# A change to a kernel

A Trainium2 kernel in raw Bass. Each change is traced through the code before it is run; then its result is given, and at the end why.

## The inputs

From the reference program:

~~~python
D_MODEL = 1024
BATCH = 1
SEQ = 512
DEPTH = 1
A_HEADS = 8
A_HEAD_DIM = 64
A_WIDTH = A_HEADS * A_HEAD_DIM
MOBA_BLOCK = 256
MOBA_TOPK = 3
MOBA_QCHUNK = 32
ROPE_THETA = 10000.0
B_HEADS = 4
B_HEAD_DIM = 128
B_WIDTH = B_HEADS * B_HEAD_DIM
MLSTM_CHUNK = 64
CONV_WIDTH = 4
D_FF = ((8 * D_MODEL + 3 * 256 - 1) // (3 * 256)) * 256
NORM_EPS = 1e-6
IN_SIZES = [A_WIDTH, A_WIDTH, A_WIDTH,
            2 * B_WIDTH,
            B_WIDTH, B_WIDTH,
            B_HEADS, B_HEADS,
            D_MODEL, D_MODEL]
IN_WIDTH = sum(IN_SIZES)
IN_SPLITS = [int(s) for s in np.cumsum(IN_SIZES)[:-1]]
CHUNK = 64
QBLK = 128
A_QBLK = CHUNK
HEAD_DIM = 64
A_DIM = A_HEADS * HEAD_DIM
IDX_HEADS = 8
IDX_DIM = 64
TOPK_MAX = 256
B_HEADS_2 = 8
B_DIM = B_HEADS_2 * HEAD_DIM
C_HEADS = 4
C_HEAD_DIM = 128
C_DIM = C_HEADS * C_HEAD_DIM
N_MEM = 256
N_BRANCH = 3
D_FF_2 = ((8 * D_MODEL // 3 + 255) // 256) * 256
REL_BUCKETS = 32
REL_MAX_DIST = 128
EPS = 1e-6
N_IN = sum(SPLIT_SIZES)
def setup_inputs(seed=0):
    out = dict(first_inputs(seed))
    for name, value in second_inputs(seed + 1).items():
        if name != "x":
            out[name + "_2"] = value
    return out
def setup_inputs(seed=0):
    import zlib
    import numpy as np
    out = dict(_drawn_inputs(seed))
    spreads = {}
    factors = {'b_igate': 64.0,
     'mlstm_norm_g': 3.429,
     'b_gate_2': 8.0,
     'g_mem_2': 8.0,
     'g_mix_post_2': 3.449,
     'g_ffn_pre_2': 3.342,
     'g_ffn_post_2': 16.196,
     'rel_bias_2': 4.226}
    for name, (base, spread) in spreads.items():
        noise = np.random.default_rng([zlib.crc32(name.encode()), seed]).standard_normal(out[name].shape)
        drawn = base * np.exp(spread * noise) if base else spread * noise
        out[name] = __import__('jax').numpy.asarray(drawn.astype(out[name].dtype))
    for name, factor in factors.items():
        out[name] = (out[name] * factor).astype(out[name].dtype)
    return out
~~~

## The kernel

This version passes the check below. Parts that the changes do not touch are left out, as marked.

~~~python
from contextlib import ExitStack, contextmanager
from itertools import product
import numpy as np
import concourse.bass as bass
from concourse import mybir
from concourse.alu_op_type import AluOpType as ALU
F32 = mybir.dt.float32
F32R = mybir.dt.float32r
BF16 = mybir.dt.bfloat16
ACT = mybir.ActivationFunctionType
AX = mybir.AxisListType
P = 128
T = 512
QT = T // P
DM = 1024
KT = DM // P
# ... lines 17 to 19 left out
NHA, DA = 8, 64
NHB, DB = 4, 128
# ... lines 22 to 28 left out
R = 3
AHEAD = R - 1
# ... lines 31 to 36 left out
FIRST = {}
UNITS = 0
for _name, _n in STAGES:
    FIRST[_name] = UNITS
    UNITS += _n
VEC = {}
# ... lines 43 to 47 left out
NVEC = _c
TAB = {}
# ... lines 50 to 64 left out
    def step(self, ins):
        self.mark(ins)
        self.eng.wait_ge(self.sem, self.value())
# ... lines 68 to 70 left out
def repeat(eng, n, body):
    starts = [t.value() for t, _ in body]
    with eng.Fori(0, n) as i:
        for (t, per), s in zip(body, starts):
            t.base, t.local = i * per + s, 0
        yield i
    for (t, per), s in zip(body, starts):
        assert t.local == per, (t.sem, t.local, per)
        t.base, t.local = s + n * per, 0
def build(nc, stream, xT, memT, vecs, tabs, relb, outT):
    with ExitStack() as ctx, ExitStack() as work:
# ... lines 82 to 91 left out
        K = 1024
        w_raw = fixed("w_raw", [P, R, DM], F32)
        w_hi = fixed("w_hi", [P, R, DM], F32R)
        w_lo = fixed("w_lo", [P, R, DM], F32R)
        u_hi = fixed("u_hi", [P, KT, T], F32R)
        o3 = at("o3", [P, KT, T], F32, place[0] - KT * T * 4)
        u_lo = fixed("u_lo", [P, KT, T], F32R)
        um_lo = at("um_lo", [P, KT, MEM], F32R, place[0] - KT * MEM * 4)
        hT = fixed("hT", [P, KT, T], F32)
# ... lines 101 to 111 left out
        acol = fixed("acol", [P, QT * NHB], F32)
        arena = (place[0] + 63) // 64 * 64
        ident = kept[:, TAB["ident"]:TAB["ident"] + P]
        ones = kept[:, TAB["ones"]:TAB["ones"] + P]
        negtri = kept[:, TAB["negtri"]:TAB["negtri"] + P]
        negones = kept[:, TAB["negones"]:TAB["negones"] + P]
        before = kept[:, TAB["before"]:TAB["before"] + P]
        upto = kept[:, TAB["upto"]:TAB["upto"] + P]
        def ar(name, shape, dt, kib):
            return at(name, shape, dt, arena + int(kib * K))
        tmp = [ar(f"tmp{i}", [P, T], F32, 99 + 2 * i) for i in range(6)]
# ... lines 123 to 134 left out
        m1_hi = ar("m1_hi", [P, KT, T], F32R, 56)
        m1_lo = ar("m1_lo", [P, KT, T], F32R, 72)
        g1a = [ar(f"g1a{k}", [P, T], F32, (80 if k < 4 else 82) + 2 * k) for k in range(KT)]
        g1b = [ar(f"g1b{k}", [P, T], F32, 40 + 2 * k) for k in range(KT)]
        rows = ar("rows", [4, 8, T], F32, 56)
        em = [ar(f"em{i}", [P, T], F32, 72 + 2 * i) for i in range(4)]
# ... lines 141 to 143 left out
        sin = ar("sin", [P, T], F32, 92)
        rotated = [tmp[4], tmp[5]]
        spread = [at("spread0", [P, 2, T], F32, mk_at), at("spread1", [P, 2, T], F32, mv_at)]
# ... lines 147 to 149 left out
        bk = ar("bk", [P, 4, T], F32, 8)
        bv = ar("bv", [P, QT, T], F32, 16)
        y2b_hi = ar("y2b_hi", [P, 4, T], F32R, 0)
        y2b_lo = ar("y2b_lo", [P, 4, T], F32R, 8)
        aq = ar("aq", [P, 4, T], F32, 24)
        ak = ar("ak", [P, 4, T], F32, 32)
# ... lines 156 to 170 left out
        bias = ar("bias", [P, NHA, T], F32, 83)
        st = [ar(f"st{i}", [P, T], F32, 64 + 2 * i) for i in range(4)]
        m2_hi = ar("m2_hi", [P, KT, T], F32R, 83)
        m2_lo = ar("m2_lo", [P, KT, T], F32R, 64)
        g2b = ar("g2b", [P, KT, T], F32, 64)
        o2 = ar("o2", [P, KT, T], F32, 0)
# ... lines 177 to 179 left out
        sticks = [tmp[0], tmp[1], at("stick2", [P, T], F32, mv_at), at("stick3", [P, T], F32, mv_at + 2 * K)]
# ... lines 181 to 190 left out
        ps = ctx.enter_context(nc.psum_tensor("ps", [P, 8, T], F32))
# ... lines 192 to 202 left out
        lo_ready = sem("lo_ready")
        w_used = sem("w_used")
        bank_free = [sem(f"bank_free{b}") for b in range(8)]
        loads = {n: sem(f"ld_{n}") for n in ("x0", "x1", "x2", "x3", "mem", "vec", "kept", "masks", "rope", "bias_in", "g1", "g2", "bias", "ikdup",
# ... lines 207 to 212 left out
        def named(n):
            if n not in nsem:
                nsem[n] = sem(n)
            return nsem[n]
        out_done = sem("out_done")
        NORMS = ["n_mix", "n_ffn", "n_mem", "n_fin", "n_mix2", "n_post2", "n_ffn2", "n_fpost2"]
# ... lines 219 to 227 stand in the diff
        def of_attention(name, kind, value):
# ... lines 229 to 231 left out
        C_STEPS = [(h, t) for h in range(NHB) for t in range(QT)]
# ... lines 233 to 242 stand in the diff
        @block.sync
        def _(sp):
            for k in range(0, KT, 2):
                sp.dma_start(hT[:, k:k + 2], xT[:, k:k + 2]).then_inc(loads[f"x{k // 2}"], 16)
            sp.dma_start(vec[:], vecs).then_inc(loads["vec"], 16)
            sp.dma_start(kept[:], tabs[:, 0:KEPT]).then_inc(loads["kept"], 16)
# ... lines 249 to 270 left out
        def _(pool):
# ... lines 272 to 275 left out
            def ring(first, last):
                start = -(-first // R)
                turns = last // R - start
                for t in range(first, start * R):
                    low_part(t % R, t + 1)
                with pool.Fori(start, start + turns) as i:
                    for slot in range(R):
# ... lines 283 to 295 stand in the diff
                    if i % 2:
# ... lines 297 to 301 left out
        def _(pe):
            uses = [Tally(pe, bank_free[b]) for b in range(8)]
            mine = Tally(pe, pe_step)
            def acquire(b):
                v = uses[b].value()
                if not (isinstance(v, int) and v == 0):
                    pe.wait_ge(bank_free[b], v)
                uses[b].use()
            def split_mm(out, wh, wl, xh, xl, start, stop):
                pe.matmul(out, wh, xh, start=start, stop=False)
                pe.matmul(out, wh, xl, start=False, stop=False)
                return pe.matmul(out, wl, xh, start=False, stop=stop)
            def tile_unit(t, slot, b, xh, xl, n=T):
                pe.wait_ge(lo_ready, t + 1)
                acquire(b)
                for k in range(KT):
                    c = slice(k * P, k * P + P)
# ... lines 319 to 342 stand in the diff
                for k in range(2 * (q % 4), 2 * (q % 4) + 2):
                    c = slice(k * P, k * P + P)
                    m = split_mm(ps[:, b, :], w_hi[:, t % R, c], w_lo[:, t % R, c], u_hi[:, k], u_lo[:, k],
                                 k == 0, k == KT - 1)
                if q % 4 == 3:
                    m.then_inc(w_used, 1)
# ... lines 349 to 368 left out
            def tiles(name, n, xh, xl, cols=T, ready=None):
# ... lines 370 to 372 left out
                for j in range(2 if ready else 0, n):
                    tile_unit(u + j, (u + j) % R, j % 2, xh, xl, cols)
# ... lines 375 to 385 stand in the diff
                        for j in range(turn):
                            tile_unit(i * turn + (u + turn + j), (u + j) % R, j % 2, xh, xl)
                for j in range(turns * turn, n):
                    tile_unit(u + j, (u + j) % R, j % 2, xh, xl)
# ... lines 390 to 421 left out
            def norm(name, n, b=2):
                acquire(b)
                pe.wait_ge(*of_norm(name, "add", KT - 1))
                pe.matmul(ps[:, b, 0:n], ones, tmp_acc(name), start=True, stop=True).then_inc(named("norm_ms"), 1)
# ... lines 426 to 429 left out
            def softmax_attention(name, steps, head_q, head_k, keys, values, extra, out_of, opens, ready, between,
# ... lines 431 to 435 left out
                for g in range(turns + 2):
# ... lines 437 to 451 left out
                    if g >= 2:
# ... lines 453 to 459 left out
                        for e, kb in sorted(product(range(2), range(nb)), key=lambda x: x[::-1] if two_heads else x):
# ... lines 461 to 464 left out
                            if kb == nb - 1:
# ... lines 466 to 472 stand in the diff
                            settle([4, 5])
# ... lines 474 to 506 left out
            tokens("va", [2, 3, 4, 5], u_hi, u_lo)
# ... lines 508 to 521 stand in the diff
            for h in range(NHB):
# ... lines 523 to 555 left out
            for j in range(8):
                if j == 1:
# ... lines 558 to 565 stand in the diff
            for j in range(4):
# ... lines 567 to 569 left out
                if j == 0:
                    pe.wait_ge(*of_norm("n_mem", "lo", KT))
# ... lines 572 to 611 left out
            turns = len(B_STEPS) // 2
# ... lines 613 to 630 stand in the diff
# ... lines 631 to 635 left out
# ... lines 636 to 646 stand in the diff
# ... lines 647 to 666 left out
            with repeat(pe, 4, [(uses[b], 2) for b in range(4)]) as i:
                for j, kind in enumerate("ggaggc"):
                    t, slot = i * 6 + (u + j), (u + j) % R
                    if kind == "g":
# ... lines 671 to 679 stand in the diff
# ... lines 680 to 695 left out
            with pe.Fori(0, 2) as i:
                for j in range(R):
                    def moving_a(k2, j=j):
# ... lines 699 to 708 stand in the diff
# ... lines 709 to 730 left out
        def _(act):
# ... lines 732 to 741 left out
            def feed_after(t):
                if t + AHEAD < UNITS:
                    feed(t + AHEAD, (t + AHEAD) % R, (t + AHEAD) // R)
# ... lines 745 to 751 left out
            def square(name, src, n, k):
                if k == 0:
                    own.step(act.activation(tmp[2][:, 0:n], src(k), ACT.Square))
                    act.sem_inc(named("norm_sq"), 1)
                else:
# ... lines 757 to 767 stand in the diff
            def norm_hi(name, dst, n):
                for k in range(KT):
                    norm_hi_tile(name, dst, n, k)
            def norm_hi_tile(name, dst, n, k):
                act.wait_ge(*of_norm(name, "u", k + 1))
                act.activation(dst[:, k], scaled[k % 4][:, 0:n], ACT.Copy).then_inc(named("norm_hi"), 1)
# ... lines 774 to 871 left out
            for j in range(8):
# ... lines 873 to 881 left out
                if j == 6:
                    act.wait_ge(named("rows_done"), 1)
                    act.dma_start(m_rows.rearrange("(h r m) -> h r m", h=NHB, r=2), rows[:, 5:7, :])\
                       .then_inc(loads["m_rows"], 16)
            def spread_rows(h):
# ... lines 887 to 892 stand in the diff
            act.wait_ge(loads["g1"], 16)
            act.dma_start(g_rep.rearrange("(p m) -> p m", p=P),
                          g_one.rearrange("(a m) -> a m", a=1).broadcast_to([P, NHA * 640])).then_inc(loads["g2"], 16)
# ... lines 896 to 906 left out
            for j in range(8):
# ... lines 908 to 912 left out
                if j >= 2:
                    act.wait_ge(named("rope_done"), j - 1)
                own.step(act.activation(tmp[j % 2][:, :], ps[:, j % 2, :], ACT.Copy,
                                        scale=DA ** -0.5 if j < 4 else 1.0))
                act.sem_inc(bank_free[j % 2], 1)
                act.sem_inc(named("rope_in"), 1)
# ... lines 919 to 959 stand in the diff
# ... lines 960 to 1095 left out
            for s, (t, h) in enumerate(I_STEPS):
# ... lines 1097 to 1103 left out
                own.step(act.activation(tmp[2 + s % 2][:, 0:KEYS[t]], ps[:, 2 + s % 4, 0:KEYS[t]], ACT.Relu,
                                        scale=DA ** -0.5))
                act.sem_inc(bank_free[2 + s % 4], 1)
# ... lines 1107 to 1110 left out
            softmax_act("mem", C_STEPS, [MEM] * QT, False, head_end, y2c_hi, "bk")
# ... lines 1112 to 1117 stand in the diff
                        w = T - B_STEPS[s][1] * P
                        act.wait_ge(named("sb_abs"), s + 1)
# ... lines 1120 to 1139 stand in the diff
                        w = T - B_STEPS[j][1] * P
# ... lines 1141 to 1148 stand in the diff
            act.wait_ge(named("sb_y"), 4)
# ... lines 1150 to 1162 stand in the diff
                feed_after(FIRST["down2b"] + j)
            act.wait_ge(*of_norm("n_fpost2", "add", 3))
            for n in range(4):
                act.wait_ge(named("n_fpost2_src"), 4 + n + 1)
                if n >= 2:
                    act.wait_ge(*of_norm("n_fpost2", "add", 3 + n - 1))
# ... lines 1169 to 1182 left out
        def _(dve):
            own = Tally(dve, dve_step)
            step = own.step
            def v(name, k):
                return vec[:, VEC[name] + k:VEC[name] + k + 1]
# ... lines 1188 to 1213 left out
            def raw_low(name, gain, k):
                dve.wait_ge(*of_norm(name, "hi", k + 1))
                dve.scalar_tensor_tensor(out=u_lo[:, k], in0=hT[:, k], scalar=v(gain, k), in1=u_hi[:, k].bitcast(F32),
                                         op0=ALU.mult, op1=ALU.subtract).then_inc(named("norm_lo"), 1)
# ... lines 1218 to 1313 left out
                    dve.sem_inc(named("rows_done"), 1)
# ... lines 1315 to 1319 left out
            silu(7)
# ... lines 1321 to 1336 stand in the diff
                                              op0=ALU.mult, op1=ALU.mult))
                step(dve.tensor_tensor(tmp[5][:, :], tmp[4][:, :], sob[:, h, :], ALU.mult))
                dve.sem_inc(named("ml_y"), 1)
            def head_low(h):
                dve.wait_ge(named("yb_hi"), h + 1)
# ... lines 1342 to 1363 stand in the diff
                    step(dve.tensor_tensor(em[2 + i % 2][:, 0:n], ps[:, 2 + i % 2, 0:n], w[:, 0:n], ALU.mult))
                    dve.sem_inc(bank_free[2 + i % 2], 1)
                    dve.sem_inc(named("ml_sc"), 1)
                    if i == 1 and h >= 1:
# ... lines 1368 to 1373 stand in the diff
                step(dve.scalar_tensor_tensor(out=tmp[1][:, :], in0=ps[:, 5, :], scalar=-1.0, in1=tmp[1][:, :],
                                              op0=ALU.mult, op1=ALU.max))
                dve.sem_inc(bank_free[5], 1)
                step(dve.reciprocal(tmp[1][:, :], tmp[1][:, :]))
                step(dve.tensor_tensor(tmp[2][:, :], ps[:, 4, :], tmp[1][:, :], ALU.mult))
                dve.sem_inc(bank_free[4], 1)
                dve.sem_inc(named("ml_h"), 1)
# ... lines 1381 to 1388 stand in the diff
            def split_up(acc, hi, lo):
                step(dve.tensor_scalar(hi, acc, 1.0, None, ALU.mult))
                step(dve.tensor_tensor(lo, acc, hi.bitcast(F32), ALU.subtract))
            for j in range(8):
                dve.wait_ge(w_used, FIRST["up1"] + j + 1)
# ... lines 1394 to 1403 left out
                        dve.sem_inc(named("m1_lo_done"), 1)
            def merge_dve():
# ... lines 1406 to 1416 left out
                with repeat(dve, 4, [(own, 12), (made, 4)]) as i:
                    for br in range(2):
# ... lines 1419 to 1422 left out
                        for g in range(2):
# ... lines 1424 to 1426 left out
                            before_it = g2b[:, bass.ds(i * 2 + g, 1)] if br == 0 else acc
                            step(dve.tensor_tensor(acc, before_it, tmp[4][:, :].unsqueeze(1), ALU.add))
                            dve.sem_inc(named("merge2_gused"), 1)
                    for g in range(2):
                        split_up(tmp[2 + g][:, :].unsqueeze(1), m2_hi[:, bass.ds(i * 2 + g, 1)],
                                 m2_lo[:, bass.ds(i * 2 + g, 1)])
# ... lines 1433 to 1440 stand in the diff
                    add_square("n_ffn", T, j - 1)
            raw_low("n_ffn", "ffn", KT - 1)
            add_square("n_ffn", T, KT - 1)
            def ffn_dve(name, gain):
# ... lines 1445 to 1470 stand in the diff
                if n < 3:
                    dve.wait_ge(named(name), n + 1)
                else:
                    dve.wait_ge(w_used, FIRST[name] + 11)
# ... lines 1475 to 1525 left out
            for g in range(turns + 3):
                if g < turns:
# ... lines 1528 to 1534 stand in the diff
                            dve.wait_ge(named("sb_e"), s - 3)
                        step(dve.tensor_scalar(sp[:, 0:w], z, 0.0, None, ALU.max))
                        dve.scalar_tensor_tensor(out=st[e][:, 0:w], in0=sp[:, 0:w], scalar=-2.0, in1=z,
                                                 op0=ALU.mult, op1=ALU.add).then_inc(named("sb_abs"), 1)
                if g >= 3:
                    h, i = B_STEPS[2 * (g - 3)]
# ... lines 1541 to 1549 stand in the diff
                        j = 2 * g + e
# ... lines 1551 to 1564 left out
            dve.wait_ge(loads["bias"], 16)
            softmax_dve("dsa", A_STEPS, KEYS, True, pair_end, y2a_hi, y2a_lo, "gate2b", lambda k: g2b[:, k])
# ... lines 1567 to 1594 stand in the diff
                step(dve.tensor_copy(o3[:, k], ps[:, 2 + k, :]))
                dve.sem_inc(bank_free[2 + k], 1)
# ... lines 1597 to 1651 left out
    parts = []
# ... lines 1653 to 1676 left out
        "gate1a": [k_tiles(cols(w1, 3592, DM))], "gate1b": [k_tiles(cols(w1, 3592 + DM, DM))],
        "up1": [x[j:j + 1] for j in range(4) for x in (up_tiles(a["w_proj_b"][0]), up_tiles(a["w_proj_a"][0]))],
        "out1": [k_tiles(a["w_out"][0])], "ffn1": [ffn(gu)],
# ... lines 1680 to 1684 left out
        "ak": [k_tiles(cols(w2, 512, 512))],
# ... lines 1686 to 1688 left out
        "out2": [k_tiles(a["w_out_2"][0])], "ffn2": [ffn(gu2)],
# ... lines 1690 to 1693 left out
        assert sum(len(x) for x in s[name]) == n, name
# ... lines 1695 to 1697 left out
    rows = np.zeros((P, NVEC), np.float32)
# ... lines 1699 to 1733 left out
    put("sin", np.tile(np.sin(ang), (4, 1)))
# ... lines 1735 to 1763 left out
~~~

## The check

Each version is built for the chip and then run in the instruction-level simulator with its race detector on. The run must end, and the outputs must be finite and agree with the reference within bounds. A version can fail by a data race, a semaphore race, a deadlock, NaN or inf, wrong values, a read of memory that it has not written, or a refusal by the build. The simulator fills memory that was never written with NaN and refuses most reads of bytes that still belong to an earlier tile. The race detector takes semaphore waits and drains, with what follows from them, as order. Queue order serves between TensorE's matmuls and transposes, except in the row-tile case below; on another engine it does not order a compute instruction's write after an earlier compute instruction's read, whatever the distance. It also counts as data races, when nothing orders them, two engines on one PSUM bank and 32-partition quadrant, reads included; two matmuls from different row tiles of one tiling mode into one bank and quadrant; and two Pool instructions in which different Q7 cores both read or both write the same 16 partitions, the cores being counted from each operand's start partition. A wait on an engine's compute instruction covers its earlier compute instructions. Most reads of SBUF or PSUM bytes last written under another tensor's name are refused, padding included.

## Change 1, to the kernel above

~~~diff
--- before.py
+++ after.py
@@ -219,9 +219,11 @@
         SPLITS = ["n_mix", "n_ffn", "n_mem", "n_mix2", "n_ffn2"]
         SCALED = ["n_mix", "n_mem", "n_mix2"]
         PER_NORM = {"sq": KT, "add": KT - 1, "ms": 1, "rs": 1}
+        POOLED = 6
+        IN_PARTS = {"sq": KT, "add": POOLED - 1, "ms": 1 + KT - POOLED, "rs": 1}
         def of_norm(name, kind, value):
             if kind in PER_NORM:
-                before_it = NORMS.index(name) * PER_NORM[kind]
+                before_it = sum((IN_PARTS if n == "n_ffn2" else PER_NORM)[kind] for n in NORMS[:NORMS.index(name)])
             else:
                 before_it = (SCALED if kind == "u" else SPLITS).index(name) * KT
             return named("norm_" + kind), before_it + value
@@ -233,10 +235,20 @@
         B_STEPS = [(2 * p + e, i) for p in range(NHA // 2) for i in reversed(range(QT)) for e in range(2)]
         I_STEPS = [(t, h) for t in range(1, QT) for h in range(NHA)]
         block = work.enter_context(nc.Block())
-        def rms_bank(h):
-            return 5 if h < NHB - 1 else 7
+        RMS_BANK = 7
+        upto_ps = ps[:, 6, 0:P]
         def pair_bank(h):
             return 6 + (h // 2) % 2
+        def stick_bank(s):
+            return 2 + s % 6
+        post_rs = ps[:, 3, :]
+        post_t = [ps[:, 4, :], ps[:, 5, :]]
+        def square_2(k):
+            return [tmp[0], tmp[1], tmp[2], tmp[4], tmp[5]][k % 5][:, :]
+        def out_banks(pair):
+            return (4, 5) if pair == 0 else (0, 1)
+        def ffn_banks(pair):
+            return (6, 7) if pair in (0, 2) else (0, 1)
         probs = [tmp[0], tmp[1], tmp[4], tmp[5]]
         probsT = [tmp[2], tmp[3]]
         scaled = [tmp[4], tmp[5], tmp[0], tmp[1]]
@@ -283,13 +295,13 @@
                         low_part(slot, i * R + (slot + 1))
                 for t in range((start + turns) * R, last):
                     low_part(t % R, t + 1)
-            ring(0, FIRST["ffn2"] + AHEAD)
-            for k in range(1, KT):
+            ring(0, FIRST["ffn2"] + R)
+            for k in range(1, POOLED):
                 pool.wait_ge(*of_norm("n_ffn2", "sq", k + 1))
                 if k >= 2:
                     pool.wait_ge(*of_norm("n_ffn2", "add", k - 1))
-                pool.tensor_tensor(tmp[2][:, :], tmp[2][:, :], tmp[k % 2][:, :], ALU.add).then_inc(named("norm_add"), 1)
-            ring(FIRST["ffn2"] + AHEAD, UNITS)
+                pool.tensor_tensor(square_2(0), square_2(0), square_2(k), ALU.add).then_inc(named("norm_add"), 1)
+            ring(FIRST["ffn2"] + R, UNITS)
             for half in range(2):
                 cols = slice(HALF * half, HALF * half + HALF)
                 for i, k in enumerate(LAST[half]):
@@ -319,24 +331,26 @@
                     m = split_mm(ps[:, b, 0:n], w_hi[:, slot, c], w_lo[:, slot, c], xh[:, k], xl[:, k],
                                  k == 0, k == KT - 1)
                 m.then_inc(w_used, 1)
-            def two_units(t, xh, xl, n, ready, before_last=None):
+            def two_units(t, xh, xl, n, ready, before_last=None, before_each=None, banks=(0, 1)):
                 pe.wait_ge(lo_ready, t + 2)
-                acquire(0)
-                acquire(1)
+                acquire(banks[0])
+                acquire(banks[1])
                 for k in range(KT):
                     if k == KT - 1 and before_last:
                         before_last()
+                    if before_each:
+                        before_each(k)
                     pe.wait_ge(*(of_norm(*ready, k + 1) if isinstance(ready, tuple) else (ready, k + 1)))
                     c = slice(k * P, k * P + P)
                     for j in range(2):
                         slot = (t + j) % R
-                        m = split_mm(ps[:, j, 0:n], w_hi[:, slot, c], w_lo[:, slot, c], xh[:, k], xl[:, k],
+                        m = split_mm(ps[:, banks[j], 0:n], w_hi[:, slot, c], w_lo[:, slot, c], xh[:, k], xl[:, k],
                                      k == 0, k == KT - 1)
                         if k == KT - 1:
                             m.then_inc(w_used, 1)
-            def quarter(name, q, off=0):
+            def quarter(name, q, off=0, bank=None):
                 t = FIRST[name] + q // 4
-                b = (q // 4 + off) % 2
+                b = (q // 4 + off) % 2 if bank is None else bank
                 if q % 4 == 0:
                     pe.wait_ge(lo_ready, t + 1)
                     acquire(b)
@@ -375,11 +389,11 @@
             def tokens(name, banks, xh, xl):
                 for j in range(4):
                     token_unit(FIRST[name] + j, j, banks, xh, xl)
-            def tiles_loop(name, n, xh, xl, ready, before_last=None):
+            def tiles_loop(name, n, xh, xl, ready, before_last=None, before_each=None, banks=lambda pair: (0, 1)):
                 u, turn = FIRST[name], 2 * R
-                two_units(u, xh, xl, T, ready, before_last)
+                two_units(u, xh, xl, T, ready, before_last, before_each, banks(0))
                 for j in range(2, turn):
-                    tile_unit(u + j, (u + j) % R, j % 2, xh, xl)
+                    tile_unit(u + j, (u + j) % R, banks(j // 2)[j % 2], xh, xl)
                 turns = n // turn
                 if turns > 1:
                     with repeat(pe, turns - 1, [(uses[0], turn // 2), (uses[1], turn // 2)]) as i:
@@ -466,7 +480,7 @@
                                 m.then_inc(named("attention_av"), 1)
                     if g < turns:
                         quarter(between, 2 * g, off)
-                    if g == 0 and after_first:
+                    if g == 1 and after_first:
                         after_first()
                     if 1 <= g <= turns:
                         if g == 1:
@@ -508,14 +522,15 @@
             for j in range(8):
                 t = FIRST["qa"] + j
                 tile_unit(t, t % R, j % 2, u_hi, u_lo)
-            pe.wait_ge(named("rows_done"), 1)
-            acquire(2)
-            for t in range(QT):
-                m = pe.matmul(ps[:, 2, NHB * t:NHB * t + NHB], rows[:, 3, t * P:t * P + P], ident[0:4, 0:4],
-                              start=True, stop=True)
-            m.then_inc(named("acol_ps"), 1)
+                if j == 5:
+                    pe.wait_ge(named("rows_done"), 1)
+                    acquire(2)
+                    for q in range(QT):
+                        m = pe.matmul(ps[:, 2, NHB * q:NHB * q + NHB], rows[:, 3, q * P:q * P + P], ident[0:4, 0:4],
+                                      start=True, stop=True)
+                    m.then_inc(named("acol_ps"), 1)
             def mean_square(h):
-                b = rms_bank(h)
+                b = RMS_BANK
                 pe.wait_ge(named("ml_sq"), h + 1)
                 acquire(b)
                 pe.matmul(ps[:, b, :], ones, tmp[1][:, :], start=True, stop=True).then_inc(named("ml_ms"), 1)
@@ -558,8 +573,8 @@
                     pe.wait_ge(*of_attention("moba", "_y", 4))
                 yh, yl = (yb_hi, yb_lo) if j % 2 == 0 else (ya_hi, ya_lo)
                 up_unit(u + j, (u + j) % R, yh, yl, 2 * (j % 2))
-            tiles_loop("out1", 8, m1_hi, m1_lo, ready=named("m1_lo_done"))
-            tiles_loop("ffn1", 44, u_hi, u_lo, ("n_ffn", "lo"), lambda: norm("n_ffn", T))
+            tiles_loop("out1", 8, m1_hi, m1_lo, ready=named("m1_lo_done"), banks=out_banks)
+            tiles_loop("ffn1", 44, u_hi, u_lo, ("n_ffn", "lo"), lambda: norm("n_ffn", T), banks=ffn_banks)
             down("down1a", [2, 3, 4, 5], named("ffn1_a"),
                  lambda: norm("n_mem", MEM, 0))
             down("down1b", [6, 7, 0, 1])
@@ -613,18 +628,18 @@
             for g in range(turns + 2):
                 if g < turns:
                     for e in range(2):
-                        acquire(2 + (2 * g + e) % 4)
+                        acquire(stick_bank(2 * g + e))
                     for e in range(2):
                         h, i = B_STEPS[2 * g + e]
                         r = slice(64 * e, 64 * e + 64)
-                        pe.matmul(ps[:, 2 + (2 * g + e) % 4, 0:T - i * P], bk[r, h // 2, i * P:i * P + P],
+                        pe.matmul(ps[:, stick_bank(2 * g + e), 0:T - i * P], bk[r, h // 2, i * P:i * P + P],
                                   bq[r, h // 2, i * P:T], start=True, stop=True).then_inc(named("sb_z"), 1)
-                    quarter("aq" if g < 8 else "ak", 2 * g % 16, 1)
+                    quarter("aq" if g < 8 else "ak", 2 * g % 16, bank=0)
                 if 1 <= g <= turns:
                     for e in range(2):
                         j = 2 * (g - 1) + e
                         h, i = B_STEPS[j]
-                        b = 2 + j % 4
+                        b = stick_bank(j)
                         w = T - i * P
                         pe.wait_ge(named("sb_sp"), j + 1)
                         pe.matmul(ps[:, b, 0:w], negtri, soft[j % 4][:, 0:w], start=False, stop=False,
@@ -636,11 +651,11 @@
                         pe.matmul(ps[:, b, 0:P], identb[:, :], maskb[:, :], start=False, stop=True,
                                   skip_group_check=True).then_inc(named("sb_e"), 1)
                 if g < turns:
-                    quarter("aq" if g < 8 else "ak", (2 * g + 1) % 16, 1)
+                    quarter("aq" if g < 8 else "ak", (2 * g + 1) % 16, bank=0)
                 if g >= 2:
                     s = 2 * (g - 2)
                     h, i = B_STEPS[s]
-                    bo = pair_bank(h)
+                    bo = 1
                     if i == QT - 1:
                         acquire(bo)
                         pe.matmul(ps[:, bo, :], zero_l[:, :], zero_r[:, :], start=True, stop=False,
@@ -671,9 +686,19 @@
                         tile_unit(t, slot, j % 3, u_hi, u_lo)
                     else:
                         up_unit(t, slot, *((y2a_hi, y2a_lo) if kind == "a" else (y2c_hi, y2c_lo)))
-            tiles_loop("out2", 8, m2_hi, m2_lo, ready=named("m2_lo_done"))
+            tiles_loop("out2", 8, m2_hi, m2_lo, ready=named("m2_lo_done"), banks=out_banks)
             norm("n_post2", T)
-            tiles_loop("ffn2", 44, u_hi, u_lo, ("n_ffn2", "lo"), lambda: norm("n_ffn2", T))
+            def mean_square_2(k):
+                if k == POOLED:
+                    acquire(2)
+                    pe.wait_ge(*of_norm("n_ffn2", "add", POOLED - 1))
+                    pe.matmul(ps[:, 2, :], ones, square_2(0), start=True, stop=False).then_inc(named("norm_ms"), 1)
+                if k == KT - 1:
+                    for last in range(POOLED, KT):
+                        pe.wait_ge(*of_norm("n_ffn2", "sq", last + 1))
+                        pe.matmul(ps[:, 2, :], ones, square_2(last), start=False, stop=last == KT - 1)\
+                          .then_inc(named("norm_ms"), 1)
+            tiles_loop("ffn2", 44, u_hi, u_lo, ("n_ffn2", "lo"), before_each=mean_square_2, banks=ffn_banks)
             down("down2a", [2, 3, 4, 5], named("ffn2_a"))
             u = FIRST["down2b"]
             def late_unit(j, slot, a, n, k2, out, x0, x1, start, stop):
@@ -699,10 +724,10 @@
                         return lambda x: x[:, bass.ds(i * (2 * R) + (2 * (1 + j) + k2), 1)].rearrange("p a n -> p (a n)")
                     whole(1 + j, i * R + (u + 1 + j), (u + 1 + j) % R, moving_a)
             whole(7, u + 7, (u + 7) % R, fixed_a(7))
-            pe.wait_ge(lo_ready, u + 11)
             acquire(2)
             acquire(3)
             for j in (8, 9, 10):
+                pe.wait_ge(lo_ready, u + j + 1)
                 for n, k2 in (sorted(product(range(4), range(2))) if j == 10 else
                               [(n, k2) for k2 in range(2) for n in range(4)]):
                     m = late_unit(j, (u + j) % R, fixed_a(j)(k2), n, k2, late_out(n, 0), 0, HALF,
@@ -757,11 +782,12 @@
                     if k >= 3:
                         act.wait_ge(*of_norm(name, "add", k - 2))
                     act.activation(tmp[k % 2][:, 0:n], src(k), ACT.Square).then_inc(named("norm_sq"), 1)
-            def root(name, n, b=2):
-                act.wait_ge(*of_norm(name, "ms", 1))
+            def root(name, n, b=2, parts=1, dst=None):
+                act.wait_ge(*of_norm(name, "ms", parts))
                 own.step(act.activation(tmp[3][:, 0:n], ps[:, b, 0:n], ACT.Ln, scale=1.0 / DM, bias=small[:, 8:9]))
                 act.sem_inc(bank_free[b], 1)
-                act.activation(tmp[3][:, 0:n], tmp[3][:, 0:n], ACT.Exp, scale=-0.5).then_inc(named("norm_rs"), 1)
+                act.activation(tmp[3][:, 0:n] if dst is None else dst, tmp[3][:, 0:n], ACT.Exp, scale=-0.5)\
+                   .then_inc(named("norm_rs"), 1)
             def raw_hi(name, gain, k):
                 act.activation(u_hi[:, k], hT[:, k], ACT.Copy, scale=vec[:, VEC[gain] + k:VEC[gain] + k + 1])\
                    .then_inc(named("norm_hi"), 1)
@@ -887,6 +913,15 @@
                 act.dma_start(spread[h % 2].rearrange("p r m -> p (r m)"),
                               m_rows[2 * T * h:2 * T * (h + 1)].rearrange("(a m) -> a m", a=1).broadcast_to([P, 2 * T]))\
                    .then_inc(loads[f"spread{h % 2}"], 16)
+            def decay(h, i):
+                s, n = QT * h + i, T - i * P
+                if i == 0:
+                    act.wait_ge(loads[f"spread{h % 2}"], 16 * (h // 2) + 16)
+                if s >= 2:
+                    act.wait_ge(named("ml_sc"), s - 1)
+                own.step(act.activation(em[i % 2][:, 0:n], spread[h % 2][:, 0, i * P:T], ACT.Relu,
+                                        bias=acol[:, NHB * i + h:NHB * i + h + 1], scale=-1.0))
+                act.activation(em[i % 2][:, 0:n], em[i % 2][:, 0:n], ACT.Exp, scale=-1.0).then_inc(named("ml_w"), 1)
             act.wait_ge(loads["m_rows"], 16)
             spread_rows(0)
             spread_rows(1)
@@ -919,41 +954,46 @@
                 for q in range(4):
                     act.dma_start(rotated[j % 2][32 * q:32 * q + 32, :], tmp[j % 2][32 * (q ^ 1):32 * (q ^ 1) + 32, :])\
                        .then_inc(loads[f"turned{j % 2}"], 16)
-            act.wait_ge(named("acol_ps"), 1)
-            own.step(act.activation(acol[:, :], ps[:, 2, 0:QT * NHB], ACT.Copy))
-            act.sem_inc(bank_free[2], 1)
-            act.sem_inc(named("acol_done"), 1)
-            act.wait_ge(named("rope_done"), 8)
+                if j == 6:
+                    act.wait_ge(named("acol_ps"), 1)
+                    own.step(act.activation(acol[:, :], ps[:, 2, 0:QT * NHB], ACT.Copy, scale=-1.0))
+                    act.sem_inc(bank_free[2], 1)
+                    act.activation(upto_ps, upto, ACT.Copy).then_inc(named("upto_in"), 1)
+                    decay(0, 0)
+                    decay(0, 1)
             def head_rms(h):
                 act.wait_ge(named("ml_ms"), h + 1)
-                own.step(act.activation(tmp[3][:, :], ps[:, rms_bank(h), :], ACT.Ln, scale=1.0 / DB,
+                own.step(act.activation(tmp[3][:, :], ps[:, RMS_BANK, :], ACT.Ln, scale=1.0 / DB,
                                         bias=small[:, 8:9]))
-                act.sem_inc(bank_free[rms_bank(h)], 1)
+                act.sem_inc(bank_free[RMS_BANK], 1)
                 act.activation(tmp[3][:, :], tmp[3][:, :], ACT.Exp, scale=-0.5).then_inc(named("ml_rs"), 1)
             def head_out(h):
                 act.wait_ge(named("ml_y"), h + 1)
                 act.activation(yb_hi[:, h], tmp[5][:, :], ACT.Copy).then_inc(named("yb_hi"), 1)
             for h in range(NHB):
-                act.wait_ge(loads[f"spread{h % 2}"], 16 * (h // 2) + 16)
+                feed_after(FIRST["gate1a"] + 2 * h)
+                if h >= 1:
+                    head_rms(h - 1)
+                decay(h, 2)
+                if h >= 1:
+                    head_out(h - 1)
+                decay(h, 3)
+                feed_after(FIRST["gate1a"] + 2 * h + 1)
+                if h == 0:
+                    act.wait_ge(named("rope_done"), 7)
                 own.step(act.activation(tmp[0][:, :], spread[h % 2][:, 1, :], ACT.Exp))
-                for i in range(QT):
-                    act.wait_ge(named("ml_arg"), QT * h + i + 1)
-                    n = T - i * P
-                    act.activation(em[i % 2][:, 0:n], em[i % 2][:, 0:n], ACT.Exp).then_inc(named("ml_w"), 1)
-                    if i == 1 and h >= 1:
-                        head_rms(h - 1)
-                    if i == 2 and h >= 1:
-                        head_out(h - 1)
-                    if i % 3 == 0:
-                        feed_after(FIRST["gate1a"] + 2 * h + i // 3)
+                act.sem_inc(named("ml_floor"), 1)
                 if h + 2 < NHB:
                     spread_rows(h + 2)
+                if h + 1 < NHB:
+                    decay(h + 1, 0)
+                    decay(h + 1, 1)
                 act.wait_ge(named("ml_h"), h + 1)
                 act.activation(tmp[1][:, :], tmp[2][:, :], ACT.Square).then_inc(named("ml_sq"), 1)
             def last_head(g):
-                if g == 0:
+                if g == 1:
                     head_rms(NHB - 1)
-                if g == 1:
+                if g == 2:
                     head_out(NHB - 1)
             softmax_act("moba", A_STEPS, KEYS, False, pair_end, ya_hi, "gate1b", last_head, mprobs, mprobsT)
             sigmoids()
@@ -1112,6 +1152,19 @@
             act.wait_ge(*of_attention("mem", "_y", 4))
             turns = len(B_STEPS) // 2
             for g in range(turns + 3):
+                if g % 2 == 0 and 2 <= g <= turns:
+                    q = g // 2 - 1
+                    act.wait_ge(w_used, FIRST["aq"] + q + 1)
+                    own.step(act.activation((aq if q < 4 else ak)[:, q % 4, :], ps[:, 0, :], ACT.Copy,
+                                            scale=DA ** -0.5 if q < 4 else 1.0))
+                    act.sem_inc(bank_free[0], 1)
+                    act.sem_inc(named("aqk_copied"), 1)
+                if g >= 3:
+                    s = 2 * (g - 3)
+                    h, i = B_STEPS[s]
+                    if i == 0:
+                        act.wait_ge(named("sb_av"), s + 2)
+                        act.activation(y2b_hi[:, h // 2], ps[:, 1, :], ACT.Copy).then_inc(named("sb_yhi"), 1)
                 if g < turns:
                     for e in range(2):
                         s = 2 * g + e
@@ -1120,20 +1173,6 @@
                         x = st[e][:, 0:w]
                         own.step(act.activation(x, x, ACT.Exp))
                         act.activation(x, x, ACT.Ln, bias=1.0).then_inc(named("sb_ln"), 1)
-                if g >= 3:
-                    s = 2 * (g - 3)
-                    h, i = B_STEPS[s]
-                    if i == 0:
-                        act.wait_ge(named("sb_av"), s + 2)
-                        act.activation(y2b_hi[:, h // 2], ps[:, pair_bank(h), :], ACT.Copy).then_inc(named("sb_yhi"), 1)
-                if g % 2 == 0 and 2 <= g <= turns:
-                    q = g // 2 - 1
-                    act.wait_ge(w_used, FIRST["aq"] + q + 1)
-                    b = (q + 1) % 2
-                    own.step(act.activation((aq if q < 4 else ak)[:, q % 4, :], ps[:, b, :], ACT.Copy,
-                                            scale=DA ** -0.5 if q < 4 else 1.0))
-                    act.sem_inc(bank_free[b], 1)
-                    act.sem_inc(named("aqk_copied"), 1)
                 if 1 <= g <= turns:
                     for e in range(2):
                         j = 2 * (g - 1) + e
@@ -1141,8 +1180,8 @@
                         act.wait_ge(named("sb_e"), j + 1)
                         if j >= 4:
                             act.wait_ge(named("sb_av"), j - 3)
-                        own.step(act.activation(sticks[j % 4][:, 0:w], ps[:, 2 + j % 4, 0:w], ACT.Exp))
-                        act.sem_inc(bank_free[2 + j % 4], 1)
+                        own.step(act.activation(sticks[j % 4][:, 0:w], ps[:, stick_bank(j), 0:w], ACT.Exp))
+                        act.sem_inc(bank_free[stick_bank(j)], 1)
                         act.sem_inc(named("sb_a"), 1)
                 if g % 2 == 0 and g < turns:
                     feed_after(FIRST["aq"] + g // 2)
@@ -1150,13 +1189,15 @@
             softmax_act("dsa", A_STEPS, KEYS, True, pair_end, y2a_hi, "gate2b")
             merge_act()
             out_act("out2", "n_post2", lambda k: o2[:, k])
-            root("n_post2", T)
+            feed_after(FIRST["ffn2"])
+            root("n_post2", T, dst=post_rs)
             for k in range(KT):
                 act.wait_ge(named("post2_x"), k + 1)
-                square("n_ffn2", lambda k: hT[:, k], T, k)
+                if k >= 6:
+                    act.wait_ge(*of_norm("n_ffn2", "add", k - 5))
+                act.activation(square_2(k), hT[:, k], ACT.Square).then_inc(named("norm_sq"), 1)
                 raw_hi("n_ffn2", "ffn2", k)
-            feed_after(FIRST["ffn2"])
-            root("n_ffn2", T)
+            root("n_ffn2", T, parts=1 + KT - POOLED)
             ffn_act("ffn2")
             down_act("down2a", "n_fpost2", lambda k: o3[:, k], 0)
             for j in range(11):
@@ -1321,16 +1362,18 @@
             dve.wait_ge(loads["rope"], 32)
             step(dve.tensor_scalar(sin[0:32, :], sin[0:32, :], -1.0, None, ALU.mult))
             step(dve.tensor_scalar(sin[64:96, :], sin[64:96, :], -1.0, None, ALU.mult))
-            for j in range(8):
+            def rope(j):
                 dst = (qa if j < 4 else ka)[:, j % 4, :]
                 dve.wait_ge(named("rope_in"), j + 1)
                 step(dve.tensor_tensor(dst, tmp[j % 2][:, :], cos[:, :], ALU.mult))
                 dve.wait_ge(loads[f"turned{j % 2}"], 64 * (j // 2) + 64)
-                step(dve.tensor_tensor(tmp[2][:, :], rotated[j % 2][:, :], sin[:, :], ALU.mult))
-                step(dve.tensor_tensor(dst, dst, tmp[2][:, :], ALU.add))
+                step(dve.tensor_tensor(rotated[j % 2][:, :], rotated[j % 2][:, :], sin[:, :], ALU.mult))
+                step(dve.tensor_tensor(dst, dst, rotated[j % 2][:, :], ALU.add))
                 dve.sem_inc(named("rope_done"), 1)
-            dve.wait_ge(named("acol_done"), 1)
+            for j in range(7):
+                rope(j)
             dve.wait_ge(named("sob_done"), 4)
+            dve.wait_ge(named("upto_in"), 1)
             def head_y(h):
                 dve.wait_ge(named("ml_rs"), h + 1)
                 step(dve.scalar_tensor_tensor(out=tmp[4][:, :], in0=tmp[2][:, :], scalar=v("mg", h), in1=tmp[3][:, :],
@@ -1342,22 +1385,13 @@
                 step(dve.tensor_tensor(yb_lo[:, h], tmp[5][:, :], yb_hi[:, h].bitcast(F32), ALU.subtract))
                 dve.sem_inc(named("yb_done"), 1)
             for h in range(NHB):
-                dve.wait_ge(loads[f"spread{h % 2}"], 16 * (h // 2) + 16)
-                def arg(i):
-                    n = T - i * P
-                    step(dve.tensor_scalar(em[i % 2][:, 0:n], spread[h % 2][:, 0, i * P:T],
-                                           acol[:, NHB * i + h:NHB * i + h + 1], 0.0, ALU.add, ALU.min))
-                    dve.sem_inc(named("ml_arg"), 1)
-                arg(0)
                 for i in range(QT):
                     if i == 0 and h >= 1:
                         filled("gate1a", 2 * h - 1, lambda k: g1a[k][:, :])
-                    if i + 1 < QT:
-                        arg(i + 1)
                     n = T - i * P
                     w = em[i % 2]
                     dve.wait_ge(named("ml_w"), QT * h + i + 1)
-                    step(dve.tensor_tensor(w[:, 0:P], w[:, 0:P], upto, ALU.mult))
+                    step(dve.tensor_tensor(w[:, 0:P], upto_ps, w[:, 0:P], ALU.mult))
                     dve.wait_ge(named("ml_s"), QT * h + i + 1)
                     if QT * h + i >= 2:
                         dve.wait_ge(named("ml_nd"), QT * h + i - 1)
@@ -1368,6 +1402,9 @@
                         head_y(h - 1)
                     if i == 2 and h >= 1:
                         head_low(h - 1)
+                    if i == 1 and h == 0:
+                        rope(7)
+                dve.wait_ge(named("ml_floor"), h + 1)
                 dve.wait_ge(named("ml_nd"), QT * (h + 1))
                 filled("gate1a", 2 * h, lambda k: g1a[k][:, :])
                 step(dve.tensor_tensor(tmp[1][:, :], ps[:, 5, :], tmp[0][:, :], ALU.max))
@@ -1381,8 +1418,9 @@
             def last_head(g):
                 if g == 0:
                     filled("gate1a", 7, lambda k: g1a[k][:, :])
+                if g == 1:
                     head_y(NHB - 1)
-                if g == 1:
+                if g == 2:
                     head_low(NHB - 1)
             softmax_dve("moba", A_STEPS, KEYS, False, pair_end, ya_hi, ya_lo, "gate1b", lambda k: g1b[k][:, :],
                         after_turn=last_head, pr=mprobs)
@@ -1433,8 +1471,9 @@
                         dve.sem_inc(named("m2_lo_done"), 1)
             for j in range(KT):
                 dve.wait_ge(w_used, FIRST["out1"] + j + 1)
-                step(dve.tensor_tensor(hT[:, j], ps[:, j % 2, :], hT[:, j], ALU.add))
-                dve.sem_inc(bank_free[j % 2], 1)
+                b = out_banks(j // 2)[j % 2]
+                step(dve.tensor_tensor(hT[:, j], ps[:, b, :], hT[:, j], ALU.add))
+                dve.sem_inc(bank_free[b], 1)
                 dve.sem_inc(named("out1_done"), 1)
                 if j >= 1:
                     raw_low("n_ffn", "ffn", j - 1)
@@ -1445,26 +1484,28 @@
                 u, per = FIRST[name], 2 * R
                 made = Tally(dve, named(name + "_e"))
                 dve.wait_ge(*of_norm("n_" + gain, "rs", 1))
-                def pair(t, k):
+                def pair(t, k, banks=(0, 1)):
                     dve.wait_ge(w_used, t + 1)
-                    step(dve.tensor_tensor(tmp[1][:, :], ps[:, 0, :], tmp[3][:, :], ALU.mult))
-                    dve.sem_inc(bank_free[0], 1)
+                    step(dve.tensor_tensor(tmp[1][:, :], ps[:, banks[0], :], tmp[3][:, :], ALU.mult))
+                    dve.sem_inc(bank_free[banks[0]], 1)
                     dve.sem_inc(named(name + "_gate"), 1)
                     made.use()
                     dve.wait_ge(named(name + "_e"), made.value())
                     step(dve.tensor_tensor(tmp[2][:, :], tmp[1][:, :], tmp[0][:, :], ALU.mult))
                     step(dve.tensor_tensor(tmp[2][:, :], tmp[2][:, :], tmp[3][:, :], ALU.mult))
                     dve.wait_ge(w_used, t + 2)
-                    step(dve.tensor_tensor(tmp[4][:, :], ps[:, 1, :], tmp[2][:, :], ALU.mult))
-                    dve.sem_inc(bank_free[1], 1)
+                    step(dve.tensor_tensor(tmp[4][:, :], ps[:, banks[1], :], tmp[2][:, :], ALU.mult))
+                    dve.sem_inc(bank_free[banks[1]], 1)
                     a = tmp[4][:, :].unsqueeze(1)
                     step(dve.tensor_scalar(a_hi[:, bass.ds(k, 1)], a, 1.0, None, ALU.mult))
                     step(dve.tensor_tensor(a_lo[:, bass.ds(k, 1)], a, a_hi[:, bass.ds(k, 1)].bitcast(F32), ALU.subtract))
                     dve.sem_inc(named(name + "_a"), 1)
                 turns = 44 // per
-                with repeat(dve, turns, [(own, 6 * R), (made, R)]) as i:
+                for j in range(R):
+                    pair(u + 2 * j, j, ffn_banks(j))
+                with repeat(dve, turns - 1, [(own, 6 * R), (made, R)]) as i:
                     for j in range(R):
-                        pair(i * per + (u + 2 * j), i * R + j)
+                        pair(i * per + (u + per + 2 * j), i * R + (R + j))
                 for j in range(turns * R, FT):
                     pair(u + 2 * j, j)
             def down_ready(name, n):
@@ -1528,7 +1569,7 @@
                     for e in range(2):
                         s = 2 * g + e
                         w = T - B_STEPS[s][1] * P
-                        z = ps[:, 2 + s % 4, 0:w]
+                        z = ps[:, stick_bank(s), 0:w]
                         dve.wait_ge(named("sb_z"), s + 1)
                         sp = soft[s % 4]
                         if s >= 4:
@@ -1541,9 +1582,8 @@
                     if i == 0:
                         y = h // 2
                         dve.wait_ge(named("sb_yhi"), y + 1)
-                        step(dve.tensor_tensor(y2b_lo[:, y], ps[:, pair_bank(h), :], y2b_hi[:, y].bitcast(F32),
-                                               ALU.subtract))
-                        dve.sem_inc(bank_free[pair_bank(h)], 1)
+                        step(dve.tensor_tensor(y2b_lo[:, y], ps[:, 1, :], y2b_hi[:, y].bitcast(F32), ALU.subtract))
+                        dve.sem_inc(bank_free[1], 1)
                         dve.sem_inc(named("sb_y"), 1)
                 if g < turns:
                     for e in range(2):
@@ -1567,28 +1607,26 @@
             merge_dve()
             for j in range(KT):
                 dve.wait_ge(w_used, FIRST["out2"] + j + 1)
-                step(dve.tensor_copy(o2[:, j], ps[:, j % 2, :]))
-                dve.sem_inc(bank_free[j % 2], 1)
+                b = out_banks(j // 2)[j % 2]
+                step(dve.tensor_copy(o2[:, j], ps[:, b, :]))
+                dve.sem_inc(bank_free[b], 1)
                 dve.sem_inc(named("out2_done"), 1)
                 if j >= 1:
                     add_square("n_post2", T, j - 1)
             add_square("n_post2", T, KT - 1)
-            def post(name, gain, src, signal):
-                dve.wait_ge(*of_norm(name, "rs", 1))
-                scaled_by = named(signal + "_scaled")
-                for k in range(KT + 2):
-                    if k < KT:
-                        if k >= 2:
-                            dve.wait_ge(named(signal), k - 1)
-                        dve.scalar_tensor_tensor(out=tmp[4 + k % 2][:, :], in0=src[:, k], scalar=v(gain, k),
-                                                 in1=tmp[3][:, :], op0=ALU.mult, op1=ALU.mult).then_inc(scaled_by, 1)
-                    if 1 <= k <= KT:
-                        dve.wait_ge(scaled_by, k)
-                        dve.tensor_tensor(hT[:, k - 1], hT[:, k - 1], tmp[4 + (k - 1) % 2][:, :], ALU.add)\
-                           .then_inc(named(signal), 1)
+            dve.wait_ge(*of_norm("n_post2", "rs", 1))
+            for k in range(KT + 2):
+                if k < KT:
                     if k >= 2:
-                        raw_low("n_ffn2", "ffn2", k - 2)
-            post("n_post2", "post2", o2, "post2_x")
+                        dve.wait_ge(named("post2_x"), k - 1)
+                    dve.scalar_tensor_tensor(out=post_t[k % 2], in0=o2[:, k], scalar=v("post2", k), in1=post_rs,
+                                             op0=ALU.mult, op1=ALU.mult).then_inc(named("post2_x_scaled"), 1)
+                if 1 <= k <= KT:
+                    dve.wait_ge(named("post2_x_scaled"), k)
+                    dve.tensor_tensor(hT[:, k - 1], post_t[(k - 1) % 2], hT[:, k - 1], ALU.add)\
+                       .then_inc(named("post2_x"), 1)
+                if k >= 2:
+                    raw_low("n_ffn2", "ffn2", k - 2)
             ffn_dve("ffn2", "ffn2")
             for k in range(4):
                 down_ready("down2a", k)
~~~

### Trace

1. Hunks in order.
   - `IN_PARTS`, `POOLED = 6`: new norm counts for n_ffn2.
   - Helpers: `RMS_BANK` 7, `upto_ps` in bank 6, `stick_bank` 2..7, `post_rs` bank 3, `post_t` banks 4 and 5, `square_2` over five tmp buffers, `out_banks`, `ffn_banks`.
   - Pool: ring boundary at `FIRST["ffn2"] + R`; five adds on `square_2`.
   - PE: banks for `two_units`, `quarter` and `tiles_loop`; `after_first` at g == 1; acol matmuls after qa unit 5; stick banks; `bo = 1`; `mean_square_2`; per-unit `lo_ready` waits in down2b.
   - ACT: `root` gets `parts` and `dst`; `decay` replaces the `ml_arg` path; stick loop reordered; n_ffn2 squares.
   - DVE: `rope`, `upto_ps`, last-head turns, out/ffn banks, and the `post` loop through PSUM.

2. Norm counts. Pool runs `range(1, POOLED)`, five increments of norm_add, against `POOLED - 1` = 5. ACT gives eight norm_sq. PE gives one norm_ms at k == 6 and two at k == 7, so 3 = `1 + KT - POOLED`, and `root` waits for 3. For n_fpost2, `of_norm` sums the new parts through n_ffn2. The counts agree.

3. Pool ring. `ring(0, FIRST["ffn2"] + R)` now needs weight unit ffn2+2 before the adds. ACT feeds it by `feed_after(FIRST["ffn2"])`, moved in front of `root("n_post2", ...)`. Its slot was last used by unit ffn2-1, an out2 unit that PE issues before the norm. No cycle.

4. ffn banks. PE turn 0: pair 0 on (6,7), pair 1 on (0,1), pair 2 on (6,7). DVE's unrolled pairs j = 0, 1, 2 use `ffn_banks(j)`, the same. Then six repeats: first pair unit u+6, k = 3; last k = 5*3+3+2 = 20; the tail is k = 21 on (0,1). PE's repeated turns stay on j % 2, three uses of each bank per turn. Matching. For out, pair 0 is on (4,5) and the rest on (0,1), the tail j = 6, 7 included; DVE reads `out_banks(3)` = (0,1).

5. mLSTM decay. The old value was min(spread + acol, 0), then Exp. The new one negates acol at the copy, takes Relu(-spread - acol), then Exp with scale -1: the same value. The em reuse at s >= 2 waits `ml_sc` s-1, which DVE gives after reading em for step s-2. `spread_rows(h + 2)` follows `own.step` reads of both rows of that spread, so the refill is ordered.

6. Does `upto_ps` in bank 6 survive? RMS moved to bank 7, and the visible mLSTM products are on 2 to 5. Bank 6 is next opened by moba's `pair_bank(0)`. DVE's last `upto_ps` read precedes ml_sc for step 16, which the head's later products depend on; their PE lines are left out, as are earlier ones. Each DVE multiply has one PSUM input, as the Trainium skill's PSUM page requires. For tmp[0] at h = 0, ACT waits rope_done 7, so rope's read at j = 6 is over. Rope 7 uses tmp[1] and tmp[5], and DVE itself writes tmp[1] only later. Nothing visible fails.

7. Stick loop: can the single banks 0 and 1 deadlock? At g = 2, PE issues z for turn 2, then the quarter needs bank 0. ACT's g = 2 begins with the copy of unit 0, complete at PE g = 1, and ACT's g = 1 needs only sb_e of turn 0, also from PE g = 1. At g = 6, `acquire(1)` needs DVE's release for pair 0. DVE at g = 6 needs sb_yhi; ACT at g = 6 copies unit 2 and then waits sb_av 8, from PE g = 5. That holds. The last copy at g = 16 is q = 7, from PE g = 15. Stick bank for step s was released at step s-6, an ACT turn already passed. It closes.

8. n_post2 in PSUM. `root` writes bank 3 from ACT; DVE waits norm "rs" first. `scalar_tensor_tensor` takes o2 from SBUF and `post_rs` from PSUM, and the add takes one `post_t` and hT: legal, fp32 writes. PE opens banks 6, 7, 0, 1, 2 in ffn2, not 3 to 5, until down2a.

9. Which buffer holds each n_ffn2 square? `[tmp[0], tmp[1], tmp[2], tmp[4], tmp[5]][k % 5]`:
   - k = 0: tmp[0], also the accumulator `square_2(0)`.
   - k = 1, 2, 3, 4: tmp[1], tmp[2], tmp[4], tmp[5].
   - k = 5: tmp[0] again.
   - k = 6, 7: tmp[1], tmp[2].

   For k = 6 and 7 the guard `if k >= 6: wait_ge(... "add", k - 5)` waits adds 1 and 2, which read those buffers. PE then reads tmp[1] and tmp[2] directly. Those two are sound.

10. What orders the k = 5 write? ACT runs `act.activation(square_2(5), hT[:, 5], ACT.Square)` onto tmp[0] after only `post2_x` 6. DVE gives post2_x from its own chain, `post2_x_scaled` and post2_x. Its `raw_low` needs norm_hi, from ACT. None of it waits for norm_add. Pool meanwhile runs adds 1 to 4, each reading and writing tmp[0]. Add 4 waits norm_sq 5 and add 2; ACT's square 5 waits for neither add 3 nor add 4. No semaphore path leads from Pool's add 4, nor even add 1, to that ACT write.

11. Does Pool's wait in the other direction help? `pool.wait_ge(sq, 6)` orders only add 5 after the write. Adds 1 to 4 stay unordered with it, on different engines over all of tmp[0]: a data race. Even if Pool kept ahead, the square of tile 5 would replace the partial sum of tiles 0 to 4, and add 5 would compute tmp[0] + tmp[0]. The mean square would be wrong too, but finite.

12. Weighing. Step 10's missing order stands on every schedule, and the race detector goes by waits rather than timing. The wrong norm of step 11 would show only in the compared output. No earlier printed place fails; omitted moba and mprobs lines limit certainty there. The forecast is a data race on tmp[0] between ACT's square 5 and Pool's adds.

Verdict before the run: it fails with a data race (chance of passing: 3 in 100).

### Result

The version failed with a data race.

~~~text
RaceCondition: Single-core race (core 0)
WRITE(tmp0_67) without proper synchronization with prior op WRITE(tmp0_67) which is Pool instruction #294, but this WRITE is only synchronized with Pool instructions through #287.
Prior Instruction I-288 :  PL TensorTensor wait:S[norm_add]>=45 out=[dt.float32@tmp0_67_set:[[512, 128], [1, 512]]] in=[dt.float32@tmp0_67_set:[[512, 128], [1, 512]], dt.float32@tmp5_72_set:[[512, 128], [1, 512]]] op=AluOpType.add  update:S[norm_add]++1
Current Instruction I-9009 : ACT Activation wait:S[post2_x]>=6 out=[dt.float32@tmp0_67_set:[[512, 128], [1, 512]]] in=[dt.float32@hT_56_set+2560:[[4096, 128], [1, 512]], 0, 1, 0] func=ActivationFunctionType.Square  update:S[norm_sq]++1
~~~

## Trying a fix

Steps 9 to 11 found it: I-9009 is ACT's square 5 (`post2_x` 6); I-288 is Pool's add 4, waiting `norm_add` 45 = 42 + 3 and reading tmp[5]. `k % 5` caused it. Squares 1 to 7 must avoid tmp[0] and wait for their buffer's add.

~~~diff
--- before.py
+++ after.py
@@ -245,5 +245,5 @@
         post_t = [ps[:, 4, :], ps[:, 5, :]]
         def square_2(k):
-            return [tmp[0], tmp[1], tmp[2], tmp[4], tmp[5]][k % 5][:, :]
+            return (tmp[0] if k == 0 else [tmp[1], tmp[2], tmp[4], tmp[5]][(k - 1) % 4])[:, :]
         def out_banks(pair):
             return (4, 5) if pair == 0 else (0, 1)
@@ -1194,6 +1194,6 @@
             for k in range(KT):
                 act.wait_ge(named("post2_x"), k + 1)
-                if k >= 6:
-                    act.wait_ge(*of_norm("n_ffn2", "add", k - 5))
+                if k >= 5:
+                    act.wait_ge(*of_norm("n_ffn2", "add", k - 4))
                 act.activation(square_2(k), hT[:, k], ACT.Square).then_inc(named("norm_sq"), 1)
                 raw_hi("n_ffn2", "ffn2", k)
~~~

Only square 0 and the sum now use tmp[0]. Squares 5, 6 and 7 reuse tmp[1], tmp[2] and tmp[4] after adds 1, 2 and 3, which read them. Those adds need only squares 1 to 3, so no cycle arises, and every count stays. PE's matmuls finish before `norm_rs`, hence before DVE rewrites tmp[2] and tmp[4]. The remaining risk is a fault in the last phases or left-out lines that this race hid. Chance of passing: 85 in 100.

The patched version passed the check.

The run confirms that the data race is gone and that no later fault shows in the check; the patched version was not run on a chip. The patch cures the fault and keeps the whole change. ACT's square 5 now waits for add 1, an order that reusing `tmp[1]` needs. The forecast's "Those adds need only squares 1 to 3" is false: add 1 waits norm_sq 2, so square 0 is needed too. "Squares 1 to 7 must avoid tmp[0] and wait for their buffer's add" is too wide: squares 1 to 4 are the first in their buffers in this norm, and only squares 5 to 7 need that wait, as the patch has it. Neither hunk was tested alone.

## Why change 1 failed

A buffer that holds a running sum may take nothing but that sum until the sum's last reader is done. The check takes semaphore waits and drains as order, and none orders ACT's write after Pool's adds. The kernel before the change was protected by accumulating in `tmp[2]`, squaring the later tiles into `tmp[k % 2]`, and waiting from `k >= 3` for add k - 2.

A chip would be harmed too (not run): by the code, add 5 takes `tmp[0]` as both operands, so the sum is wrong in any order.

The trace in hindsight. Steps 9 to 11 decided it. Step 10 has one false detail: "Add 4 waits norm_sq 5 and add 2". The code gives `k - 1` = 3, which the message's wait confirms; the finding does not depend on it. Step 7's "ACT's g = 1 needs only sb_e of turn 0" is also false: ACT waits there for sb_abs 3 and 4 too. DVE gives those after sb_z 3 and 4, which PE issues at g = 1, so the conclusion of step 7 stands. The other recounted numbers hold: 3 norm_ms, 6 repeated DVE turns with last k = 20, and sb_av 8 at g = 6. Step 6 rested partly on left-out PE lines; the patched version keeps those lines and passes, which settles that doubt for the check. Step 11's wrong mean square is the same fault, and the patched version is free of it.

To carry over. When a change rotates buffers by a modulus and one of them is also an accumulator, check that no later index wraps onto the accumulator while the sum is still needed. A wait cannot help when the last add needs the value that overwrote the sum. For the other buffers, check that from the first wrap on a wait or a drain, or an order that follows from them, puts each write after that buffer's last reader.
